# A change to a kernel

A Trainium2 kernel in raw Bass. Each change is traced through the code before it is run; then its result is given, and at the end why.

## The inputs

From the reference program:

~~~python
D_MODEL = 1024
BATCH = 1
SEQ = 256
DEPTH = 1
DEC_BATCH = 8
DEC_SEQ = 8
PAST_LEN = 2048
PAGE_SIZE = 128
GLA_HEADS = 4
GLA_DK = D_MODEL // 8
GLA_DV = D_MODEL // 4
GLA_KEY = GLA_HEADS * GLA_DK
GLA_VAL = GLA_HEADS * GLA_DV
GATE_RANK = 16
GATE_NORMALIZER = 16.0
GLA_CHUNK = 64
RMS_EPS = 1e-6
POOL_GROUPS = 4
POOL_WIDTH = D_MODEL // 2
POOL_GC = POOL_WIDTH // POOL_GROUPS
POOL_WINDOWS = (2, 4, 8, 16)
POOL_WMAX = 16
POOL_BUF = POOL_WMAX - 1
N_EXPERTS = 32
TOP_K = 4
D_FF = D_MODEL
SWIGLU_LIMIT = 7.0
GLU_ALPHA = 1.702
MOE_BLOCK = 128
LN_EPS = 1e-5
DEEPNORM_ALPHA = (2.0 * DEPTH) ** 0.25
DEEPNORM_BETA = (8.0 * DEPTH) ** -0.25
IN_SIZES = (GLA_KEY, GLA_KEY, GLA_VAL, GATE_RANK, GLA_VAL, POOL_WIDTH, D_MODEL, D_MODEL)
N_IN = sum(IN_SIZES)
kernel_name = 'gla_pool_gated_moe_deepnorm_step'
~~~

The reference program's inputs, by name, type and shape:

~~~text
x_prompt: float32 [1, 256, 1024]
x_sample: float32 [8, 8, 1024]
state_gla: float32 [1, 8, 4, 128, 256]
state_pool: float32 [1, 8, 15, 512]
w_in: float32 [1, 1024, 5648]
w_gk2: float32 [1, 16, 512]
b_gk: float32 [1, 512]
gla_norm_w: float32 [1, 256]
w_branch_gla: float32 [1, 1024, 1024]
w_pool_grp: float32 [1, 4, 128, 128]
pool_scale: float32 [1, 512]
w_branch_pool: float32 [1, 512, 1024]
b_gates: float32 [1, 2048]
w_out: float32 [1, 1024, 1024]
ln1_g: float32 [1, 1024]
ln1_b: float32 [1, 1024]
w_router: float32 [1, 1024, 32]
b_router: float32 [1, 32]
w_gu: float32 [1, 32, 1024, 2048]
b_gu: float32 [1, 32, 2048]
w_down: float32 [1, 32, 1024, 1024]
b_down: float32 [1, 32, 1024]
ln2_g: float32 [1, 1024]
ln2_b: float32 [1, 1024]
~~~

## The kernel

This version passes the check below. Parts that the changes do not touch are left out, as marked.

~~~python
from contextlib import ExitStack
import concourse.bass as bass
from concourse import mybir
D = 1024
KC = D // 128
NP, B, L = 256, 8, 8
NS = B * L
NT = NP + NS
HEADS, DK, DV = 4, 128, 256
C = 64
PBUF = 15
NE, TOPK = 32, 4
CAP = 64
PASSES = NT // CAP
RANKS = 24
# ... lines 16 to 18 left out
TILES = [(0, 128), (128, 128), (256, 64)]
ORDER = (2, 0, 1)
RING = 8
HIGH = 8
XLOW = 10
MORE = 4
MORE_AT = 12
SLOTS = (MORE_AT + MORE) // 2
UNIT = 2048
WIDE = 2 * UNIT
PAIR = 2 * WIDE
# ... lines 30 to 37 left out
UP_UNITS, DOWN_UNITS = KC // 2, KC // 4
EXP_UNITS = UP_UNITS + DOWN_UNITS
# ... lines 40 to 65 left out
PERIOD = 4
CST = {}
# ... lines 68 to 70 left out
    CST[_name] = (NCST, _n)
# ... lines 72 to 77 left out
        at, n = CST[name]
# ... lines 79 to 95 left out
    lists = np.stack([ids, (ids // NE) * CAP])
    return c, starts.reshape(128, HEADS * NT), lists.reshape(1, -1)
NID = NE * (PASSES - 1)
# ... lines 99 to 118 left out
CONST = 26624
BGU = CONST + NCST
COLS = BGU + 512
# ... lines 122 to 124 left out
MISC = DEC + 48
ARENA = MISC + 48
# ... lines 127 to 132 left out
RES = 3840
# ... lines 134 to 137 left out
SLOT_T = 8376
WS = 8696
LOW1 = 8704
SG = 9728
HIGH_H = VR
LOW2 = KLT
MX = 14336
RT = 14344
ACTT = 14848
LISTS = ACTT
U1 = 15360
BDR = 15872
GWT = 16896
# ... lines 151 to 160 stand in the diff
    ALU = mybir.AluOpType
    ACT = mybir.ActivationFunctionType
    ds = bass.ds
    with ExitStack() as ctx:
        def sem(name):
            return ctx.enter_context(nc.semaphore(name))
        f32r = mybir.dt.float32r
        with nc.sbuf_tensor("under_x", [128, G], f32), nc.sbuf_tensor("x_alone", [128, KC * NT], f32) as x_alone:
            pass
        with nc.sbuf_tensor("arena_r", [128, ARENA], f32r) as ar_r, \
                nc.sbuf_tensor("ring_r", [128, MORE_AT, UNIT], f32r) as ring_r:
            pass
        ar = ctx.enter_context(nc.sbuf_tensor("arena", [128, ARENA], f32))
        ring = ctx.enter_context(nc.sbuf_tensor("ring", [128, MORE_AT, UNIT], f32))
        with nc.sbuf_tensor("alone_r", [128, WIDE], f32r) as alone_r:
            pass
        alone = ctx.enter_context(nc.sbuf_tensor("alone", [128, WIDE], f32))
        top_idx = ctx.enter_context(nc.sbuf_tensor("top_idx", [128, 8], u32))
        later = ctx.enter_context(nc.sbuf_tensor("later", [1, 2, RANKS], i32))
        n_later = ctx.enter_context(nc.sbuf_tensor("n_later", [1, 8], i32))
        ps = [ctx.enter_context(nc.psum_tensor(f"bank{i}", [128, 512], f32)) for i in range(8)]
        def reg(at, n, *dims, p=128, p0=0):
            v = ar[p0:p0 + p, at:at + n]
            if len(dims) == 1:
                v = v.rearrange("p (a b) -> p a b", a=dims[0])
            if len(dims) == 2:
                v = v.rearrange("p (a b c) -> p a b c", a=dims[0], b=dims[1])
            return v
# ... lines 189 to 191 left out
        ident = cst("ident")
# ... lines 193 to 234 left out
        wr_rows = reg(FOLD + 320, 2 * NE, 2)
        oh1 = reg(OH1, 128)
# ... lines 237 to 244 stand in the diff
        lrt = ar[0:16, KE + 640:KE + 960]
        x_raw = x_alone[:, :].rearrange("p (c t) -> p c t", c=KC)
        bdn_rows = ar[0:3 * NE, BDR:BDR + D]
# ... lines 248 to 251 left out
        cols = reg(COLS, 42)
# ... lines 253 to 261 left out
        actt = reg(ACTT, 512, KC)
        g1 = reg(G1, 512, KC)
        u1 = reg(U1, 512, KC)
        sg = reg(SG, 512, KC)
        hg = reg(G1, 512)
        hu = reg(U1, 512)
        res_parts = (ar_r[:, RES:RES + D], ar_r[:, BDR:BDR + D])
        slot_t = (ar_r[:, SLOT_T:SLOT_T + NT], ar_r[:, GWT:GWT + NT])
        slot_w = reg(WS, 2)
# ... lines 271 to 277 left out
        lists = ar[0:1, LISTS:LISTS + 2 * NID]
# ... lines 279 to 281 left out
        rstd = reg(MISC + 14, 1)
        eps_rms = reg(MISC + 16, 1)
        eps_ln = reg(MISC + 17, 1)
        idxf = reg(MISC + 22, 8)
# ... lines 286 to 298 stand in the diff
        alone_in = sem("alone_in")
        idle_ready = sem("idle_ready")
# ... lines 301 to 309 left out
        ln2_in = sem("ln2_in")
# ... lines 311 to 313 left out
        y_stored = sem("y_stored")
# ... lines 315 to 362 left out
        gwt_ready = sem("gwt_ready")
        lists_ready = sem("lists_ready")
# ... lines 365 to 372 stand in the diff
        later_done = sem("later_done")
        held_again = sem("held_again")
        var_last = sem("var_last")
        std_last = sem("std_last")
        seeded = sem("seeded")
        shift_last = sem("shift_last")
        whitened = sem("whitened")
        gained = sem("gained")
        y_gained = sem("y_gained")
        y_final_0 = sem("y_final_0")
# ... lines 383 to 402 left out
        up_used = sem("up_used")
        down_used = sem("down_used")
# ... lines 405 to 407 left out
        gate_ready = sem("gate_ready")
        swish_ready = sem("swish_ready")
        act_ready = sem("act_ready")
        res_ready = sem("res_ready")
        pieces = sem("pieces")
        added = sem("added")
        blk = sem("blk_step")
# ... lines 415 to 458 left out
        POSITIONS = [XLOW, MORE_AT, MORE_AT + 2, 0, 2, 4, 6, HIGH]
        FIRST_UNITS = [(1, None), (2, None), (0, ("gb", 7)), (3, LAST[MIX_UNITS[-7]]), (4, LAST[MIX_UNITS[-5]]),
# ... lines 461 to 467 stand in the diff
            if pos < 0:
                return alone[:, :]
            s = POSITIONS[pos]
            if s < MORE_AT:
                return ring[:, s:s + 2, :].rearrange("p s n -> p (s n)")
            return reg(MORE_SLOTS + (s - MORE_AT) * UNIT, WIDE)
# ... lines 474 to 483 left out
        def landed(n, m=None):
            if n == LONE:
                return alone_in, 16
            s, value = LANDED[n]
            return filled[s], value if m is None else m * (16 * PERIOD * EXP_UNITS // SLOTS) + value
        def landed_later(pos, b):
            s = POSITIONS[pos]
            return filled[s], b * 16 + 16 * (FILLS[s] + 1)
        def by_chunk(view, t):
            if t == 0:
# ... lines 494 to 501 stand in the diff
            for i in range(2):
                sp.dma_start(x_raw[:, 4 * i:4 * i + 4, :],
                             x_t[:, 4 * i * NT:4 * (i + 1) * NT].rearrange("p (c t) -> p c t", t=NT)).then_inc(x_in[i], 16)
            for n, (kind, i) in enumerate(MIX_UNITS):
                if n == 2:
                    sp.dma_start(wlr, w_lr.rearrange("p (c n) -> p c n", n=16)).then_inc(small_in, 16)
# ... lines 508 to 511 left out
                if n == 0:
                    sp.dma_start(ring[:, 0, 0:UNIT // 2], w_mix[0, :, 0:UNIT // 2]).then_inc(first_half_in, 16)
                    sp.dma_start(ring[:, 0, UNIT // 2:], w_mix[0, :, UNIT // 2:]).then_inc(filled[0], 16)
                else:
                    sp.dma_start(ring[:, n % RING, :], w_mix[n, :, :]).then_inc(filled[n % RING], 16)
                if n == 2 * RING:
                    sp.wait_ge(*full(("v", 3, 2)))
# ... lines 519 to 534 stand in the diff
                       else reg(MORE_SLOTS + (s - MORE_AT) * UNIT, PAIR))
                sp.dma_start(dst, (w_gu if is_up else w_down)[ds(e, 1), j // 2, :, :].rearrange("e p n -> p (e n)"))\
                    .then_inc(filled[s], 16)
            def wait_used(n, m=None):
                was_up, e, j = unit_at(n)
                count = e * (UP_UNITS if was_up else DOWN_UNITS) + j + 1
                if m is not None:
                    count = m * (PERIOD * (UP_UNITS if was_up else DOWN_UNITS)) + count
                sp.wait_ge(up_used if was_up else down_used, count)
# ... lines 544 to 550 stand in the diff
                load_pair(is_up, e if m is None else m * PERIOD + e, j, place(n))
            sp.wait_ge(stored_s, 16 * HEADS)
            sp.wait_ge(stored_p, 16 * HEADS)
            sp.wait_ge(po_ready, 5)
            sp.wait_ge(stored, 16 * 2)
            sp.wait_ge(late_in, 16 * (3 + B))
# ... lines 557 to 562 left out
            with sp.Fori(0, (NE - 3) // PERIOD) as loop:
                m = sp.snap(loop)
                for n in range(FIRST_PAIR, FIRST_PAIR + PERIOD * EXP_UNITS, 2):
# ... lines 566 to 573 stand in the diff
                with sp.Fori(0, count) as b:
                    e = sp.value_load(later[0:1, 1, ds(b, 1)], min_val=0, max_val=NE - 1)
# ... lines 576 to 588 stand in the diff
        @block.gpsimd
        def _(pool):
            pool.wait_ge(filled[1], 16)
            pool.dma_start(starts, c_starts).then_inc(starts_in, 16)
            pool.wait_ge(filled[3], 16)
# ... lines 594 to 618 left out
            for t, (t0, n) in enumerate(TILES):
                src = x_p[0, t0:t0 + n, :] if t < 2 else x_s.rearrange("b s d -> (b s) d")
                pool.dma_start(xr[0:n, t, :], src).then_inc(x_again, 16)
            pool.wait_ge(*full(("grp", 3)))
            pool.dma_start(ln1[0], ln1_g[0:1, :].broadcast_to([128, D])).then_inc(ln1_in, 16)
            pool.dma_start(ln1[1], ln1_b[0:1, :].broadcast_to([128, D])).then_inc(ln1_in, 16)
            pool.wait_ge(*full(("lg", 1)))
# ... lines 626 to 635 stand in the diff
            pool.wait_ge(y_gained, 1)
            nc.gpsimd.tensor_tensor(first, first, ln2[1][:, 0:512], ALU.add).then_inc(y_final_0, 1)
            pool.wait_ge(whitened, 2)
            nc.gpsimd.tensor_tensor(second, second, ln2[0][:, 512:], ALU.mult).then_inc(gained, 1)
            pool.wait_ge(stored, 16 * 2)
            pool.wait_ge(ln2_in, 32)
        @block.tensor
        def _(pe):
            mm = nc.tensor.matmul
# ... lines 645 to 652 left out
            def weights_times(kind, i, rhs, chunks=KC, per_unit=2, between=None):
# ... lines 654 to 657 left out
                f0 = (i % per_unit) * 128
# ... lines 659 to 964 left out
            def expert_up(where, block, gathers=None, between=(), after=(1, 3)):
                for j in range(UP_UNITS):
                    if gathers is not None and j % 2 == 0:
                        pe.wait_ge(xgt_ready, 2 * gathers - 1 + j // 2)
                    pos, landing = where(j)
                    pe.wait_ge(*landing)
                    w = slot_view(pos).rearrange("p (c n) -> p c n", c=2)
                    for c in range(2):
                        for i in range(2):
                            for side in range(2):
                                last = mm(ex[i][side * CAP:(side + 1) * CAP, :],
                                          xgt[:, 2 * j + c, block * CAP:(block + 1) * CAP],
                                          w[:, c, i * D + side * 512:i * D + (side + 1) * 512],
                                          start=j == 0 and c == 0, stop=j == UP_UNITS - 1 and c == 1)
                    last.then_inc(up_used, 1)
                    if between and j in after:
                        between[after.index(j)]()
            def turn_up(idx):
                pe.wait_ge(hg_ready, idx + 1)
                for c in range(4):
                    nc.tensor.transpose(ex[2][:, c * 128:(c + 1) * 128], hg[:, c * 128:(c + 1) * 128], ident)
                pe.wait_ge(hu_ready, idx + 1)
# ... lines 987 to 1003 stand in the diff
                    if j == 0 and between is not None:
                        between()
            def units(is_up, e, m=None):
                def where(j):
                    n = UNIT_SEQ[(is_up, e, j)]
                    return place(n), landed(n, m)
                return where
            def scatter(pair, of_quad, blocks, part):
                pe.wait_ge(res_ready, blocks)
                pe.wait_ge(slot_ready, pair + 1)
                for i in range(3 * part, 3 * part + 3):
                    t, half = i // 2, i % 2
                    t0 = (0, 128, NT - 128)[t]
# ... lines 1017 to 1029 left out
            def down_bias(part):
# ... lines 1031 to 1034 left out
                for i in range(3 * part, 3 * part + 3):
                    t0 = (0, 128, NT - 128)[i // 2]
                    f0 = i % 2 * 512
                    if i >= 3:
# ... lines 1039 to 1051 stand in the diff
                turn_up(e)
                expert_up(units(True, 4 * q + 1, m), 1,
                          between=[turn_weights, lambda: down_bias(0)] if first else [lambda: scatter(2 * quad - 1, 1, e, 0), lambda: scatter(2 * quad - 1, 1, e, 1)])
# ... lines 1055 to 1062 left out
                else:
                    pe.wait_ge(added, 12 * quad - 2)
                    expert_down(e, units(False, 4 * q, m), between=lambda: turn_slots(0))
                turn_up(e + 1)
                def gather_rest():
                    gather_half(1, 1)
# ... lines 1069 to 1074 stand in the diff
                pe.wait_ge(slot_ready, 2 * quad + 1)
                expert_down(e + 1, units(False, 4 * q + 1, m), between=lambda: turn_slots(1))
            def second_pair(q, m=None):
                quad = q if m is None else m + q
# ... lines 1079 to 1081 left out
                expert_up(units(True, 4 * q + 3, m), 3,
                          between=[lambda: scatter(2 * quad, 0, e, 0), lambda: scatter(2 * quad, 0, e, 1)])
# ... lines 1084 to 1093 left out
                expert_down(e + 1, units(False, 4 * q + 3, m))
            def final_pair():
# ... lines 1096 to 1123 stand in the diff
            pe.wait_ge(h_ready, 6)
            last_gather(1)
# ... lines 1126 to 1140 left out
            count = pe.value_load(n_later[0:1, 0:1], min_val=0, max_val=RANKS)
            with pe.If(count > 0):
                pe.sem_inc(pieces, 6)
                with pe.Fori(0, count) as loop:
# ... lines 1145 to 1149 left out
                    expert_up(lambda j: (LATER_AT + j, landed_later(LATER_AT + j, b)), 0, gathers=b + NE // 4 + 2)
                    turn_up(b + NE)
                    expert_down(b + NE, lambda j: (LATER_AT + UP_UNITS + j, landed_later(LATER_AT + UP_UNITS + j, b)))
# ... lines 1153 to 1159 stand in the diff
            steps = [0]
            def link(ins):
                steps[0] += 1
                ins.then_inc(act_step, 1)
                act.wait_ge(act_step, steps[0])
# ... lines 1165 to 1322 left out
            def keep_half(pair, half, count):
                s0 = pair * 128
                act.wait_ge(gathered, 2 * count - 1 + half)
                A(xgt[:, 4 * half:4 * half + 4, s0:s0 + 128], ex[6 + half][:, :].rearrange("p (c s) -> p c s", s=128),
                  ACT.Copy).then_inc(xgt_ready, 1)
            def keep_four(half, count):
                act.wait_ge(gathered, 2 * count - 1 + half)
                for i in range(2):
# ... lines 1331 to 1341 stand in the diff
                    act.wait_ge(act_ready, idx)
                act.wait_ge(up_used, (idx + 1) * UP_UNITS)
                A(hg, ex[0][:, :], ACT.Copy).then_inc(hg_ready, 1)
            def swish(idx):
                act.wait_ge(gate_ready, idx + 1)
                A(sg[:, :, :], g1[:, :, :], ACT.Sigmoid, scale=GLU_ALPHA).then_inc(swish_ready, 1)
            def keep_output(idx, pair, half, count):
                act.wait_ge(slot_ready, count)
                act.wait_ge(down_used, (idx + 1) * DOWN_UNITS)
                p0 = half * CAP
# ... lines 1352 to 1355 left out
            def quad_of_blocks(quad, first=False, last=False):
# ... lines 1357 to 1362 left out
                    keep_half(1, 1, 2)
                keep_slots(0, quad * 2 + 1, (e, e + 1))
# ... lines 1365 to 1391 stand in the diff
                    keep_four(1, quad + 3)
                    swish(e + 3)
# ... lines 1394 to 1404 left out
            with act.Fori(1, NE // 4 - 1) as quad:
                quad_of_blocks(act.snap(quad))
            quad_of_blocks(NE // 4 - 1, last=True)
# ... lines 1408 to 1414 stand in the diff
                    e = act.value_load(later[0:1, 1, ds(b, 1)], min_val=0, max_val=NE - 1)
                    keep_pair(0, b + NE // 4 + 2)
                    keep_slots(0, b + NE // 2 + 1, (e,))
# ... lines 1418 to 1426 stand in the diff
                for half in range(2):
                    A(y[:, 0, half * 512:(half + 1) * 512], held[0][half][:, :], ACT.Identity,
                      scale=rstd2[:, 0:1], bias=shift).then_inc(whitened, 1)
        @block.vector
        def _(dve):
            V = nc.vector
            steps = [0]
            def link(ins):
                steps[0] += 1
                ins.then_inc(dve_step, 1)
                dve.wait_ge(dve_step, steps[0])
# ... lines 1438 to 1525 left out
            for h in range(HEADS):
# ... lines 1527 to 1556 left out
                for b in range(B):
                    name = ("kvs", h, b // 2)
                    ins = V.scalar_tensor_tensor(ss_st[h % 2][:, b, :], ss_st[h % 2][:, b, :], dec[:, h, 4 + b:5 + b],
# ... lines 1560 to 1639 left out
            for i in range(8):
                dve.wait_ge(*full(("bb", i)))
                ins = V.tensor_tensor(gb[:, i, :], gb[:, i, :], bank(("bb", i))[:, 0:NT], ALU.mult)
# ... lines 1643 to 1766 left out
            for half in range(2):
                part = hrow[:, 1, half * 512:(half + 1) * 512]
# ... lines 1769 to 1778 left out
            def make_later(col):
                return V.tensor_tensor(onehot[:, 0, :, 0:CAP], cst("iota64").unsqueeze(1).broadcast_to([128, 3, CAP]),
                                       rank[:, :, ds(col, 1)].broadcast_to([128, 3, CAP]), ALU.is_equal)
            def keep_up(idx):
                if not (isinstance(idx, int) and idx == 0):
# ... lines 1784 to 1790 stand in the diff
                    V.tensor_tensor(dst.rearrange("p (h c) s -> p h c s", h=2),
                                    ex[2 + i][:, :].rearrange("p (c h s) -> p h c s", h=2, s=CAP),
                                    bias.broadcast_to([128, 2, 4, CAP]), ALU.add).then_inc(blk, 1)
                dve.wait_ge(blk, base + 1)
                V.tensor_scalar(g1[:, :, :], g1[:, :, :], LIMIT, None, ALU.min).then_inc(gate_ready, 1)
                dve.wait_ge(blk, base + 2)
                V.tensor_scalar(u1[:, :, :], u1[:, :, :], LIMIT, -LIMIT, ALU.min, ALU.max).then_inc(blk, 1)
                dve.wait_ge(blk, base + 3)
                dve.wait_ge(gate_ready, idx + 1)
# ... lines 1800 to 1808 stand in the diff
                    n = TILES[t][1]
                    dve.wait_ge(pieces, pair * 6 + i + 1)
                    piece = y[0:n, t, half * 512:(half + 1) * 512]
                    V.tensor_tensor(piece, piece, ex[5 + i % 3][128 - n:, :], ALU.add).then_inc(added, 1)
            def low_output(idx, pair, half):
                dve.wait_ge(res_high, idx + 1)
                p0 = half * CAP
                for side in range(2):
                    f0 = side * 512
# ... lines 1818 to 1835 left out
            def quad_of_blocks(quad, first=False, last=False):
# ... lines 1837 to 1854 left out
                if not last:
                    dve.wait_ge(slots_turned, quad * 2 + 2)
                    make_onehot(e + 4, 0)
                    make_onehot(e + 6, 1).then_inc(onehot_ready, 1)
                add_pieces(quad * 2, 0)
                keep_up(e + 3)
# ... lines 1861 to 1875 stand in the diff
            for p in range(1, PASSES):
                last = V.tensor_scalar(rank[:, :, p * NE:(p + 1) * NE], rank[:, :, 0:NE], -float(CAP * p), None, ALU.add)
# ... lines 1878 to 1920 left out
            for r in range(RANKS // 8):
                src = found[:, (r % 2) * NID:(r % 2 + 1) * NID]
                dst = found[:, (1 - r % 2) * NID:(2 - r % 2) * NID]
# ... lines 1924 to 1926 left out
            link(V.tensor_copy(later[0:1, 0, :], top24))
            V.tensor_scalar(later[0:1, 1, :], later[0:1, 0, :], NE - 1, None, ALU.bitwise_and).then_inc(lists_ready, 1)
# ... lines 1929 to 1936 stand in the diff
                quad_of_blocks(dve.snap(quad))
            quad_of_blocks(NE // 4 - 1, last=True)
# ... lines 1939 to 1949 stand in the diff
                    V.memset(part[CAP:, :].bitcast(f32), 0.0)
                with dve.Fori(0, count) as loop:
# ... lines 1952 to 1958 left out
                    low_output(b + NE, 0, 0)
                    add_pieces(b + NE // 2, 0)
# ... lines 1961 to 2005 stand in the diff
def laid_out(given):
    import numpy as np
# ... lines 2008 to 2013 left out
    units = []
# ... lines 2015 to 2021 left out
    laid = [chunks(u) for u in units]
    laid[0] = laid[0].reshape(128, KC, 2, 128).swapaxes(1, 2).reshape(128, UNIT)
    a["w_mix"] = np.stack(laid)
# ... lines 2025 to 2030 stand in the diff
                           a["ln1_g"][0], a["ln1_b"][0]]).reshape(42, 128).T
    a["cols"] = np.concatenate([c_cols, bgu, vecs,
                                np.broadcast_to(a["b_router"][0], (128, NE))], axis=1)
    return a
def kernel(**inputs):
    import numpy as _np
    import concourse.bacc as _bacc
    from concourse import mybir as _mybir
    from concourse.bass_utils import run_bass_kernel_spmd as _run
# ... lines 2040 to 2046 stand in the diff
    for i, shape in enumerate(OUTPUTS):
# ... lines 2048 to 2051 left out
~~~

## The check

Each version is built for the chip and then run in the instruction-level simulator with its race detector on. The run must end, and the outputs must be finite and agree with the reference within bounds. A version can fail by a data race, a semaphore race, a deadlock, NaN or inf, wrong values, a read of memory that it has not written, or a refusal by the build. The simulator fills memory that was never written with NaN and refuses most reads of bytes that still belong to an earlier tile.

## Change 1, to the kernel above

~~~diff
--- before.py
+++ after.py
@@ -151,10 +151,10 @@
 GWR = 17216
 LOW0 = 17408
 MORE_SLOTS = 18432
-LN2 = MORE_SLOTS
+SAMPLE_T = MX + 184
 def build(nc, x_p, x_s, state_gla, state_pool, w_gk2, w_grp,
           ln1_g, ln1_b, w_router, w_gu, w_down, b_down, ln2_g, ln2_b, x_t, w_mix, w_lr,
-          c_cols, c_starts, c_lists, y_p, y_s, ngp, npp, ngs, nps):
+          c_cols, c_starts, c_lists, w_last, y_p, y_s, ngp, npp, ngs, nps):
     f32 = mybir.dt.float32
     i32 = mybir.dt.int32
     u32 = mybir.dt.uint32
@@ -237,8 +237,8 @@
         pool_out_p = ar[0:PBUF, SP + 1024:SP + 1536]
         pool_out_s = ar[0:NS, SS:SS + 512]
         ln1 = (reg(KR, D), reg(BB, D))
-        ln2 = (reg(LN2, D), reg(LN2 + D, D))
-        LN2_FREE = (NE - 1) * UP_UNITS + 3
+        ln2 = (alone[:, 0:D], alone[:, D:2 * D])
+        ln2_both = (alone[:, 2 * D:2 * D + 512], alone[:, 2 * D + 512:3 * D])
         LATER_AT = SLOTS - EXP_UNITS
         wlr = reg(KE, KC * 16, KC)
         wgk2 = ar[0:16, KE + 128:KE + 640]
@@ -286,13 +286,13 @@
         sm = reg(MISC + 30, 3 * TOPK, 3)
         rsum = reg(MISC + 42, 3)
         rstd2 = reg(MISC + 45, 3)
-        lower = reg(MX, 128)
+        sample_t = ar_r[:, SAMPLE_T:SAMPLE_T + 3 * NS]
         st_last = reg(MX + 128, 36, 3, 2)
         mv_last = reg(MX + 164, 6, 3)
         shift = reg(MX + 170, 1)
         top24 = ar[0:1, LISTS + 4 * NID:LISTS + 4 * NID + RANKS]
         low = ar[0:1, LISTS + 4 * NID + RANKS:LISTS + 4 * NID + 2 * RANKS]
-        filled = [sem(f"slot{i}_filled") for i in range(MORE_AT + MORE)]
+        filled = {i: sem(f"slot{i}_filled") for i in [*range(RING), *range(RING, MORE_AT + MORE, 2)]}
         bank_full = [sem(f"bank{i}_full") for i in range(8)]
         bank_free = [sem(f"bank{i}_free") for i in range(8)]
         x_in = [sem(f"x_in{i}") for i in range(2)]
@@ -365,8 +365,12 @@
         yb_full = sem("yb_full")
         yb_used = sem("yb_used")
         y_final = sem("y_final")
-        tail_in = sem("tail_in")
-        lower_ready = sem("lower_ready")
+        tail_in = [sem(f"tail_in{i}") for i in range(2)]
+        sides_zero = sem("sides_zero")
+        ln2_spread = sem("ln2_spread")
+        ln2_kept = sem("ln2_kept")
+        ln2_packed = sem("ln2_packed")
+        last_down = sem("last_down")
         out_high = sem("out_high")
         out_ready = sem("out_ready")
         last_pieces = sem("last_pieces")
@@ -461,7 +465,7 @@
                        (7, LAST[("bb", 1)]), (5, LAST[MIX_UNITS[-3]]), (6, LAST[MIX_UNITS[-1]])]
         MIX_FILLS = [len(range(s, NMIX, RING)) if s < RING else 0 for s in range(MORE_AT + MORE)]
         FIRST_PAIR = LONE + SLOTS + 2
-        LAST_PAIR = NE * EXP_UNITS - 4
+        LAST_PAIR = NE * EXP_UNITS - 8
         def place(n):
             return -1 if n == LONE else (n - (n > LONE)) % SLOTS
         def slot_view(pos):
@@ -494,8 +498,10 @@
                 return view[:, :, 0:NP].rearrange("p h (c i) -> p h c i", i=C)
             return view[:, :, NP:NT].rearrange("p h (c i) -> p h c i", i=L)
         ex = [ps[(i + EX0) % 8] for i in range(8)]
-        held = [(ex[5], ex[6]), (ex[7], ex[0]), (ex[1], ex[3])]
-        ROWS = [slice(0, 128), slice(0, 128), slice(NS, 128)]
+        held = [(ex[5], ex[6]), (ex[7], ex[0])]
+        both = ex[1]
+        HELD = [(ex[5][:, :], 128, 0, 0), (ex[6][:, :], 128, 0, 1), (ex[7][:, :], 128, 1, 0), (ex[0][:, :], 128, 1, 1),
+                (both[0:NS, :], NS, 2, 0), (both[NS:, :], NS, 2, 1)]
         block = ctx.enter_context(nc.Block())
         @block.sync
         def _(sp):
@@ -519,16 +525,12 @@
                     is_up, e, j = unit_at(LONE)
                     sp.dma_start(slot_view(-1), (w_gu if is_up else w_down)[e, j // 2, :, j % 2 * WIDE:(j % 2 + 1) * WIDE])\
                         .then_inc(alone_in, 16)
-            def load_unit(is_up, e, j, pos, halves=False):
+            def load_unit(is_up, e, j, pos):
                 signal = alone_in if pos < 0 else filled[POSITIONS[pos]]
                 dst = slot_view(pos)
                 src = (w_gu if is_up else w_down)[ds(e, 1), j // 2, :, j % 2 * WIDE:(j % 2 + 1) * WIDE]\
                     .rearrange("e p n -> p (e n)")
-                if halves:
-                    sp.dma_start(dst[:, 0:UNIT], src[:, 0:UNIT]).then_inc(signal, 16)
-                    sp.dma_start(dst[:, UNIT:], src[:, UNIT:]).then_inc(tail_in, 16)
-                else:
-                    sp.dma_start(dst, src).then_inc(signal, 16)
+                sp.dma_start(dst, src).then_inc(signal, 16)
             def load_pair(is_up, e, j, pos):
                 s = POSITIONS[pos]
                 dst = (ring[:, s:s + 4, :].rearrange("p s n -> p (s n)") if s < MORE_AT
@@ -544,7 +546,7 @@
             def next_unit(n):
                 wait_used(n - SLOTS - (n - SLOTS <= LONE))
                 is_up, e, j = unit_at(n)
-                load_unit(is_up, e, j, place(n), halves=n == NE * EXP_UNITS - 1)
+                load_unit(is_up, e, j, place(n))
             def next_pair(n, m=None):
                 wait_used(n + 1 - SLOTS, m)
                 is_up, e, j = unit_at(n)
@@ -566,8 +568,15 @@
                     next_pair(n, m)
             for n in range(FIRST_PAIR + (NE - 3) // PERIOD * PERIOD * EXP_UNITS, LAST_PAIR + 2, 2):
                 next_pair(n)
-            for n in range(LAST_PAIR + 2, NE * EXP_UNITS):
+            for n in range(LAST_PAIR + 2, NE * EXP_UNITS - 2):
                 next_unit(n)
+            for half in range(2):
+                n = NE * EXP_UNITS - 2 + half
+                wait_used(n - SLOTS)
+                dst = slot_view(place(n))
+                sp.dma_start(dst[:, 0:UNIT], w_last[:, 2 * half * UNIT:(2 * half + 1) * UNIT])\
+                    .then_inc(filled[POSITIONS[place(n)]], 16)
+                sp.dma_start(dst[:, UNIT:], w_last[:, (2 * half + 1) * UNIT:(2 * half + 2) * UNIT]).then_inc(tail_in[half], 16)
             sp.wait_ge(lists_ready, 1)
             count = sp.value_load(n_later[0:1, 0:1], min_val=0, max_val=RANKS)
             with sp.If(count > 0):
@@ -576,13 +585,14 @@
                     sp.wait_ge(down_used, b * DOWN_UNITS + NE * DOWN_UNITS)
                     for j in range(EXP_UNITS):
                         load_unit(j < UP_UNITS, e, j if j < UP_UNITS else j - UP_UNITS, LATER_AT + j)
-            for t, half, done, count in ((0, 0, y_final_0, 1), (1, 0, y_final, 1), (1, 1, y_final, 2),
-                                         (0, 1, y_final_0, 2), (2, 0, y_final, 3), (2, 1, y_final, 4)):
-                t0, n = TILES[t]
+            for t, half, done, count in ((0, 0, y_final_0, 1), (1, 0, y_final, 1), (1, 1, y_final, 2), (0, 1, y_final_0, 2)):
                 f0 = half * 512
-                dst = y_p[0, t0:t0 + n, :] if t < 2 else y_s.rearrange("b s d -> (b s) d")
                 sp.wait_ge(done, count)
-                sp.dma_start(dst[:, f0:f0 + 512], y[ROWS[t], t, f0:f0 + 512]).then_inc(y_stored, 16)
+                sp.dma_start(y_p[0, t * 128:(t + 1) * 128, f0:f0 + 512], y[:, t, f0:f0 + 512]).then_inc(y_stored, 16)
+            sp.wait_ge(y_final, 3)
+            for half in range(2):
+                sp.dma_start(y_s.rearrange("b s d -> (b s) d")[:, half * 512:(half + 1) * 512],
+                             y[half * NS:(half + 1) * NS, 2, 0:512]).then_inc(y_stored, 16)
             sp.wait_ge(y_stored, 16 * 6)
             sp.wait_ge(stored_s, 16 * 4)
             sp.wait_ge(stored_p, 16 * 4)
@@ -626,10 +636,13 @@
             pool.dma_start(lists, c_lists).then_inc(late_in, 16)
             for i in range(3):
                 pool.dma_start(bdn_rows[i * NE:(i + 1) * NE, :], b_down[0, :, :]).then_inc(bdn_in, 16)
-            pool.wait_ge(up_used, LN2_FREE)
-            pool.dma_start(ln2[0], ln2_g[0:1, :].broadcast_to([128, D])).then_inc(ln2_in, 16)
-            pool.dma_start(ln2[1], ln2_b[0:1, :].broadcast_to([128, D])).then_inc(ln2_in, 16)
-            pool.wait_ge(ln2_in, 32)
+            pool.dma_start(y[NS:NS + 1, 2, :], ln2_g[0:1, :]).then_inc(ln2_in, 16)
+            pool.dma_start(y[NS + 32:NS + 33, 2, :], ln2_b[0:1, :]).then_inc(ln2_in, 16)
+            pool.wait_ge(ln2_kept, 4)
+            for i in range(4):
+                rows = slice(i % 2 * NS, (i % 2 + 1) * NS)
+                nc.gpsimd.tensor_copy(ln2_both[i // 2][rows, :], ln2[i // 2][rows, i % 2 * 512:(i % 2 + 1) * 512])                    .then_inc(ln2_packed, 1)
+                pool.wait_ge(ln2_packed, i + 1)
             first, second = y[:, 0, 0:512], y[:, 0, 512:]
             pool.wait_ge(whitened, 1)
             nc.gpsimd.tensor_tensor(first, first, ln2[0][:, 0:512], ALU.mult).then_inc(y_gained, 1)
@@ -987,17 +1000,15 @@
                 for c in range(4):
                     last = nc.tensor.transpose(ex[3][:, c * 128:(c + 1) * 128], hu[:, c * 128:(c + 1) * 128], ident)
                 last.then_inc(turned, 1)
-            def expert_down(idx, where, between=None, out=ex[4], halves=False):
+            def expert_down(idx, where, between=None):
                 pe.wait_ge(act_ready, idx + 1)
                 for j in range(DOWN_UNITS):
                     pos, landing = where(j)
                     pe.wait_ge(*landing)
                     w = slot_view(pos).rearrange("p (c n) -> p c n", c=4)
                     for c in range(4):
-                        if halves and j == DOWN_UNITS - 1 and c == 2:
-                            pe.wait_ge(tail_in, 16)
                         for side in range(2):
-                            last = mm(out[side * CAP:(side + 1) * CAP, :], actt[:, 4 * j + c, :],
+                            last = mm(ex[4][side * CAP:(side + 1) * CAP, :], actt[:, 4 * j + c, :],
                                       w[:, c, side * 512:(side + 1) * 512], start=j == 0 and c == 0,
                                       stop=j == DOWN_UNITS - 1 and c == 3)
                     last.then_inc(down_used, 1)
@@ -1039,13 +1050,47 @@
                         pe.wait_ge(yb_used, i - 2)
                     mm(ex[5 + i % 3][:, :], gwt[:, t0:t0 + 128], bdn_parts[:, f0:f0 + 512],
                        start=True, stop=True).then_inc(yb_full, 1)
-            def hold_output(pieces_held, stop):
-                for i in pieces_held:
-                    t, half = i // 2, i % 2
-                    n = TILES[t][1]
-                    last = mm(held[t][half][:, :], ident if t < 2 else lower[0:NS, :], y[0:n, t, half * 512:(half + 1) * 512],
-                              start=True, stop=stop)
+            def spread_row(i):
+                p0 = NS + 32 * i
+                if i == 0:
+                    pe.wait_ge(ln2_in, 32)
+                    pe.wait_ge(added, 12 * (NE // PERIOD - 1))
+                else:
+                    pe.wait_ge(ln2_kept, 2)
+                for half in range(2):
+                    at = CONST + CST["ones"][0]
+                    mm(ex[6 + half][:, :], ar[p0:p0 + 1, at:at + 128], y[p0:p0 + 1, 2, half * 512:(half + 1) * 512],
+                       start=True, stop=True).then_inc(ln2_spread, 1)
+            def hold_output():
+                for out, n, t, half in HELD:
+                    last = mm(out, ident[0:n, 0:n], y[0:n, t, half * 512:(half + 1) * 512], start=True, stop=True)
                 return last
+            def down_by_columns(j):
+                half, part = divmod(j, 2)
+                n = NE * EXP_UNITS - 2 + half
+                if part:
+                    pe.wait_ge(tail_in[half], 16)
+                else:
+                    pe.wait_ge(*landed(n))
+                w = slot_view(place(n))[:, part * UNIT:(part + 1) * UNIT].rearrange("p (c n) -> p c n", c=4)
+                for c in range(4):
+                    for side in range(2):
+                        last = mm(ex[2 + half][side * CAP:(side + 1) * CAP, 0:256], g1[:, 4 * part + c, :],
+                                  w[:, c, side * 256:(side + 1) * 256], start=part == 0 and c == 0, stop=part == 1 and c == 3)
+                if part:
+                    last.then_inc(last_down, 1)
+                    pe.wait_ge(last_down, half + 1)
+                    pe.sem_inc(down_used, 1)
+            def last_scatter(half):
+                for a, done in ((0, out_high), (1, out_ready)):
+                    pe.wait_ge(done, 2 * half + 2)
+                    for t in range(3):
+                        bank_t = held[t][half] if t < 2 else both
+                        w = slot_t[1][:, t * 128:(t + 1) * 128] if t < 2 else sample_t[:, (1 - half) * NS:(1 - half) * NS + 128]
+                        last = mm(bank_t[:, :], w, res_parts[a][:, half * 512:(half + 1) * 512],
+                                  start=False, stop=a == 1, skip_group_check=True)
+                        if a == 1 and (t < 2 or half == 1):
+                            last.then_inc(last_pieces, 1)
             def first_pair(q, m=None, first=False):
                 quad = q if m is None else m + q
                 e = 4 * quad
@@ -1069,6 +1114,8 @@
                     turn_slots(0)
                 if first:
                     expert_up(units(True, 2), 2, gathers=2, between=[gather_rest], after=(1,))
+                elif m is None:
+                    expert_up(units(True, 4 * q + 2), 2, between=[lambda: spread_row(0), lambda: spread_row(1)], after=(0, 2))
                 else:
                     expert_up(units(True, 4 * q + 2, m), 2)
                 pe.wait_ge(res_ready, e + 1)
@@ -1096,28 +1143,20 @@
                 pair, e = NE // 2 - 1, NE - 2
                 turn_up(e)
                 pe.wait_ge(slot_ready, pair + 1)
+                pe.wait_ge(ln2_kept, 4)
                 expert_up(units(True, e + 1), 3, between=[lambda: scatter(pair - 1, 0, e, 0), lambda: scatter(pair - 1, 0, e, 1)], after=(1, 2))
                 pe.wait_ge(act_ready, e + 1)
                 turn_up(e + 1)
-                def hold_one():
-                    pe.wait_ge(added, 6 * pair)
-                    pe.wait_ge(lower_ready, 1)
-                    pe.wait_ge(gate_ready, e + 2)
-                    pe.wait_ge(blk, 4 * e + 6)
-                    hold_output(range(5, 6), True)
-                expert_down(e, units(False, e), between=hold_one)
-                expert_down(e + 1, units(False, e + 1), out=ex[2], halves=True)
+                expert_down(e, units(False, e))
+                pe.wait_ge(act_ready, e + 2)
+                for j in range(3):
+                    down_by_columns(j)
                 pe.wait_ge(res_ready, e + 1)
-                pe.wait_ge(seeded, 5)
-                for half in range(2):
-                    for a, done in ((0, out_high), (1, out_ready)):
-                        pe.wait_ge(done, half + 1)
-                        for t in range(3):
-                            t0 = (0, 128, NT - 128)[t]
-                            last = mm(held[t][half][:, :], slot_t[1][:, t0:t0 + 128], res_parts[a][:, half * 512:(half + 1) * 512],
-                                      start=False, stop=a == 1, skip_group_check=True)
-                            if a == 1:
-                                last.then_inc(last_pieces, 1)
+                pe.wait_ge(seeded, 6)
+                pe.wait_ge(sides_zero, 1)
+                down_by_columns(3)
+                last_scatter(0)
+                last_scatter(1)
             pe.wait_ge(oh1_ready, 1)
             pe.wait_ge(h_ready, 5)
             last_gather(0)
@@ -1153,7 +1192,7 @@
                     scatter(b + NE // 2, 0, b + NE + 1, 0)
                     scatter(b + NE // 2, 0, b + NE + 1, 1)
                 pe.wait_ge(later_done, 1)
-                hold_output(range(6), True).then_inc(held_again, 1)
+                hold_output().then_inc(held_again, 1)
         @block.scalar
         def _(act):
             A = nc.scalar.activation
@@ -1331,11 +1370,14 @@
                     c0 = 4 * half + 2 * i
                     last = A(xgt[:, c0:c0 + 2, :], ex[6 + i][:, :].rearrange("p (c s) -> p c s", s=256), ACT.Copy)
                 last.then_inc(xgt_ready, 1)
-            def keep_slots(pair, count, experts):
+            def keep_slots(pair, count, experts, last=False):
                 act.wait_ge(slots_turned, count)
                 for half, e in enumerate(experts):
                     p0 = half * CAP
                     A(slot_w[p0:p0 + CAP, pair:pair + 1], ex[5][p0:p0 + CAP, ds(NT + e, 1)], ACT.Copy)
+                if last:
+                    act.wait_ge(sides_zero, 1)
+                    A(sample_t[:, NS:2 * NS], ex[5][:, NP:NT], ACT.Copy)
                 A(slot_t[pair], ex[5][:, 0:NT], ACT.Copy).then_inc(slot_ready, 1)
             def keep_gate(idx):
                 if not (isinstance(idx, int) and idx == 0):
@@ -1365,27 +1407,32 @@
                 keep_output(e, 0, 0, quad * 2 + 1)
                 if not first:
                     swish(e + 1)
+                if last:
+                    for i in range(4):
+                        act.wait_ge(ln2_spread, i + 1)
+                        A(alone[:, i * 512:(i + 1) * 512], ex[6 + i % 2][:, :], ACT.Copy).then_inc(ln2_kept, 1)
                 keep_gate(e + 2)
-                keep_slots(1, quad * 2 + 2, (e + 2, e + 3))
+                keep_slots(1, quad * 2 + 2, (e + 2, e + 3), last)
                 keep_output(e + 1, 0, 1, quad * 2 + 1)
                 swish(e + 2)
                 keep_gate(e + 3)
                 if last:
                     act.wait_ge(added, 6 * (NE // 2 - 1))
-                    for i in range(5):
-                        t, half = i // 2, i % 2
-                        n = TILES[t][1]
+                    for i, (out, n, t, half) in enumerate(HELD):
                         if i == 3:
                             act.wait_ge(hg_ready, NE)
                         elif i == 4:
                             act.wait_ge(hu_ready, NE)
-                        A(held[t][half][ROWS[t], :], y[0:n, t, half * 512:(half + 1) * 512], ACT.Copy).then_inc(seeded, 1)
+                        A(out, y[0:n, t, half * 512:(half + 1) * 512], ACT.Copy).then_inc(seeded, 1)
                     swish(e + 3)
                     keep_output(e + 2, 1, 0, quad * 2 + 2)
-                    act.wait_ge(down_used, NE * DOWN_UNITS)
-                    for side in range(2):
-                        A(res_parts[0][CAP:, side * 512:(side + 1) * 512], ex[2][side * CAP:(side + 1) * CAP, :],
-                          ACT.Copy, scale=slot_w[CAP:, 1:2]).then_inc(out_high, 1)
+                    A(rstd, eps_ln, ACT.Sqrt)
+                    for half in range(2):
+                        act.wait_ge(last_down, half + 1)
+                        for side in range(2):
+                            f0 = half * 512 + side * 256
+                            A(res_parts[0][CAP:, f0:f0 + 256], ex[2 + half][side * CAP:(side + 1) * CAP, 0:256],
+                              ACT.Copy, scale=slot_w[CAP:, 1:2]).then_inc(out_high, 1)
                 else:
                     keep_four(0, quad + 3)
                     keep_output(e + 2, 1, 0, quad * 2 + 2)
@@ -1408,7 +1455,7 @@
             act.wait_ge(lists_ready, 1)
             count = act.value_load(n_later[0:1, 0:1], min_val=0, max_val=RANKS)
             with act.If(count > 0):
-                act.wait_ge(out_ready, 2)
+                act.wait_ge(out_ready, 4)
                 act.sem_inc(res_high, 1)
                 with act.Fori(0, count) as loop:
                     b = act.snap(loop)
@@ -1418,9 +1465,9 @@
                     keep_gate(b + NE)
                     swish(b + NE)
                     keep_output(b + NE, 0, 0, b + NE // 2 + 1)
-            for t, rows in enumerate(ROWS):
+            for t in range(3):
                 act.wait_ge(var_last, t + 1)
-                A(rstd2[rows, t:t + 1], mv_last[rows, t, 1:2], ACT.Sqrt, bias=eps_ln[rows]).then_inc(std_last, 1)
+                A(rstd2[:, t:t + 1], mv_last[:, t, 1:2], ACT.Sqrt, bias=eps_ln).then_inc(std_last, 1)
                 if t != 1:
                     continue
                 act.wait_ge(shift_last, 1)
@@ -1784,7 +1831,7 @@
                     dve.wait_ge(act_ready, idx)
                 dve.wait_ge(up_used, (idx + 1) * UP_UNITS)
                 V.tensor_copy(hu, ex[1][:, :]).then_inc(hu_ready, 1)
-            def gated(idx, e, base, actt_read=None):
+            def gated(idx, e, base, out=actt):
                 dve.wait_ge(turned, idx + 1)
                 for i, dst in ((0, g1), (1, u1)):
                     bias = bgu[:, 8 * i:8 * i + 8, ds(e, 1)].rearrange("p (h c) a -> p h c a", h=2)
@@ -1800,9 +1847,7 @@
                 V.scalar_tensor_tensor(u1[:, :, :], u1[:, :, :], 1.0, g1[:, :, :], ALU.add, ALU.mult).then_inc(blk, 1)
                 dve.wait_ge(blk, base + 4)
                 dve.wait_ge(swish_ready, idx + 1)
-                if actt_read is not None:
-                    dve.wait_ge(down_used, actt_read)
-                V.tensor_tensor(actt[:, :, :], u1[:, :, :], sg[:, :, :], ALU.mult).then_inc(act_ready, 1)
+                V.tensor_tensor(out[:, :, :], u1[:, :, :], sg[:, :, :], ALU.mult).then_inc(act_ready, 1)
             def add_pieces(pair, part):
                 for i in range(3 * part, 3 * part + 3):
                     t, half = i // 2, i % 2
@@ -1861,15 +1906,17 @@
                 add_pieces(quad * 2, 1)
                 if not last:
                     low_output(e + 2, 1, 0)
-                gated(e + 3, e + 3, e * 4 + 12, actt_read=(e + 3) * DOWN_UNITS if last else None)
+                gated(e + 3, e + 3, e * 4 + 12, out=g1 if last else actt)
                 if last:
                     low_output(e + 2, 1, 0)
-                    for side in range(2):
-                        f0 = side * 512
-                        dve.wait_ge(out_high, side + 1)
-                        V.scalar_tensor_tensor(res_parts[1][CAP:, f0:f0 + 512], ex[2][side * CAP:(side + 1) * CAP, :],
-                                               slot_w[CAP:, 1:2], res_parts[0][CAP:, f0:f0 + 512],
-                                               ALU.mult, ALU.subtract).then_inc(out_ready, 1)
+                    for half in range(2):
+                        for side in range(2):
+                            f0 = half * 512 + side * 256
+                            dve.wait_ge(out_high, 2 * half + side + 1)
+                            V.scalar_tensor_tensor(res_parts[1][CAP:, f0:f0 + 256],
+                                                   ex[2 + half][side * CAP:(side + 1) * CAP, 0:256],
+                                                   slot_w[CAP:, 1:2], res_parts[0][CAP:, f0:f0 + 256],
+                                                   ALU.mult, ALU.subtract).then_inc(out_ready, 1)
                 else:
                     keep_up(e + 4)
                     low_output(e + 3, 1, 1)
@@ -1929,8 +1976,7 @@
             dve.wait_ge(lists_ready, 1)
             dve.sem_inc(freed(("cnt",)), 1)
             make_onehot(2, 1).then_inc(onehot_ready, 1)
-            V.memset(lower[0:NS, 0:NS], 0.0)
-            V.tensor_copy(lower[0:NS, NS:], ident[0:NS, 0:NS]).then_inc(lower_ready, 1)
+            V.memset(sample_t.bitcast(f32), 0.0).then_inc(sides_zero, 1)
             keep_up(0)
             quad_of_blocks(0, first=True)
             with dve.Fori(1, NE // 4 - 1) as quad:
@@ -1939,11 +1985,9 @@
             count = dve.value_load(n_later[0:1, 0:1], min_val=0, max_val=RANKS)
             with dve.If(count > 0):
                 dve.wait_ge(slots_turned, NE // 2)
-                dve.wait_ge(last_pieces, 6)
-                for i in range(6):
-                    t, half = i // 2, i % 2
-                    n = TILES[t][1]
-                    V.tensor_copy(y[0:n, t, half * 512:(half + 1) * 512], held[t][half][ROWS[t], :]).then_inc(added, 1)
+                dve.wait_ge(last_pieces, 5)
+                for out, n, t, half in HELD:
+                    V.tensor_copy(y[0:n, t, half * 512:(half + 1) * 512], out).then_inc(added, 1)
                 dve.sem_inc(res_ready, 1)
                 V.memset(onehot[:, 0, :, CAP:].bitcast(f32), 0.0)
                 for part in res_parts:
@@ -1961,45 +2005,44 @@
                     add_pieces(b + NE // 2, 1)
                 V.memset(res_parts[1][CAP:, 0:8].bitcast(f32), 0.0).then_inc(later_done, 1)
                 dve.wait_ge(held_again, 1)
-            dve.wait_ge(ln2_in, 32)
-            for t, rows in enumerate(ROWS):
-                dve.wait_ge(last_pieces, t + 1)
-                V.bn_stats(st_last[rows, t, 0, :], held[t][0][rows, :])
-            for t, rows in enumerate(ROWS):
-                dve.wait_ge(last_pieces, t + 4)
-                link(V.bn_stats(st_last[rows, t, 1, :], held[t][1][rows, :]))
-                V.bn_aggr(mv_last[rows, t, :], st_last[rows, t, :, :]).then_inc(var_last, 1)
-                if t == 1:
-                    dve.wait_ge(var_last, 1)
-                    dve.wait_ge(std_last, 1)
-                    link(V.reciprocal(rstd2[:, 0:1], rstd2[:, 0:1]))
-                    V.scalar_tensor_tensor(shift, mv_last[:, 0, 0:1], -1.0, rstd2[:, 0:1], ALU.mult, ALU.mult)\
-                        .then_inc(shift_last, 1)
+            for half in range(2):
+                for t in range(2):
+                    dve.wait_ge(last_pieces, 2 * half + t + 1)
+                    stat = V.bn_stats(st_last[:, t, half, :], held[t][half][:, :])
+                    if half:
+                        link(stat)
+                        V.bn_aggr(mv_last[:, t, :], st_last[:, t, :, :]).then_inc(var_last, 1)
+            dve.wait_ge(var_last, 1)
+            dve.wait_ge(std_last, 1)
+            link(V.reciprocal(rstd2[:, 0:1], rstd2[:, 0:1]))
+            V.scalar_tensor_tensor(shift, mv_last[:, 0, 0:1], -1.0, rstd2[:, 0:1], ALU.mult, ALU.mult)\
+                .then_inc(shift_last, 1)
+            dve.wait_ge(last_pieces, 5)
+            link(V.bn_stats(st_last[:, 2, 0, :], both[:, :]))
+            V.tensor_copy(st_last[0:NS, 2, 1, :], st_last[NS:, 2, 0, :])
+            link(V.tensor_copy(st_last[NS:, 2, 1, :], st_last[0:NS, 2, 0, :]))
+            V.bn_aggr(mv_last[:, 2, :], st_last[:, 2, :, :]).then_inc(var_last, 1)
             def over(t, half):
                 f0 = half * 512
-                rows = ROWS[t]
-                return V.scalar_tensor_tensor(y[rows, t, f0:f0 + 512], held[t][half][rows, :], mv_last[rows, t, 0:1],
-                                              ln2[0][rows, f0:f0 + 512], ALU.subtract, ALU.mult)
-            def finished(t):
-                rows = ROWS[t]
-                for half in range(2):
-                    f0 = half * 512
-                    V.scalar_tensor_tensor(y[rows, t, f0:f0 + 512], y[rows, t, f0:f0 + 512], rstd2[rows, t:t + 1],
-                                           ln2[1][rows, f0:f0 + 512], ALU.mult, ALU.add).then_inc(y_final, 1)
+                src, gain = (held[t][half], ln2[0][:, f0:f0 + 512]) if t < 2 else (both, ln2_both[0])
+                return V.scalar_tensor_tensor(y[:, t, f0:f0 + 512], src[:, :], mv_last[:, t, 0:1], gain, ALU.subtract, ALU.mult)
+            def finished(t, half):
+                f0 = half * 512
+                V.scalar_tensor_tensor(y[:, t, f0:f0 + 512], y[:, t, f0:f0 + 512], rstd2[:, t:t + 1],
+                                       ln2[1][:, f0:f0 + 512] if t < 2 else ln2_both[1], ALU.mult, ALU.add).then_inc(y_final, 1)
+            dve.wait_ge(ln2_packed, 4)
             dve.wait_ge(var_last, 2)
             over(1, 0)
             over(1, 1)
             dve.wait_ge(var_last, 3)
-            over(2, 0)
-            last = over(2, 1)
-            link(last)
+            link(over(2, 0))
             dve.wait_ge(std_last, 3)
-            V.reciprocal(rstd2[:, 1:2], rstd2[:, 1:2])
-            link(V.reciprocal(rstd2[ROWS[2], 2:3], rstd2[ROWS[2], 2:3]))
-            finished(1)
+            link(V.reciprocal(rstd2[:, 1:3], rstd2[:, 1:3]))
+            finished(1, 0)
+            finished(1, 1)
             dve.wait_ge(gained, 1)
             V.tensor_tensor(y[:, 0, 512:], y[:, 0, 512:], ln2[1][:, 512:], ALU.add).then_inc(y_final_0, 1)
-            finished(2)
+            finished(2, 0)
 INPUTS = ["x_prompt", "x_sample", "state_gla", "state_pool", "w_gk2", "w_pool_grp",
           "ln1_g", "ln1_b", "w_router", "w_gu", "w_down", "b_down", "ln2_g", "ln2_b"]
 OUTPUTS = [(1, NP, D), (B, L, D), (1, 1, HEADS, DK, DV), (1, 1, PBUF, 512), (1, B, HEADS, DK, DV), (1, B, PBUF, 512)]
@@ -2025,6 +2068,7 @@
     a["w_lr"] = chunks(w_in[:, COL0["lr"]:COL0["lr"] + 16])
     a["w_gu"] = a["w_gu"].reshape(NE, UP_UNITS // 2, 4, 128, 2 * D).swapaxes(2, 3).reshape(NE, UP_UNITS // 2, 128, PAIR)
     a["w_down"] = a["w_down"].reshape(NE, DOWN_UNITS // 2, 8, 128, D).swapaxes(2, 3).reshape(NE, DOWN_UNITS // 2, 128, PAIR)
+    a["w_last"] = a["w_down"][NE - 1, 0].reshape(128, KC, 2, 512).swapaxes(1, 2).reshape(128, PAIR)
     c_cols, a["starts"], a["lists"] = constants()
     bgu = a["b_gu"][0].reshape(NE, 16, 128).transpose(2, 1, 0).reshape(128, 512)
     vecs = np.concatenate([a["b_gates"][0], a["b_gk"][0], a["gla_norm_w"][0], a["pool_scale"][0],
@@ -2040,7 +2084,7 @@
     nc = _bacc.Bacc("TRN2", target_bir_lowering=False, num_devices=1, dynamic_dma_scratch_size=2048)
     arrays, args = {}, []
     laid = laid_out(inputs)
-    named = [(n, _np.ascontiguousarray(laid[n])) for n in INPUTS + ["x_t", "w_mix", "w_lr", "cols", "starts", "lists"]]
+    named = [(n, _np.ascontiguousarray(laid[n])) for n in INPUTS + ["x_t", "w_mix", "w_lr", "cols", "starts", "lists", "w_last"]]
     for name, a in named:
         arrays[f"in_{name}"] = a
         args.append(nc.dram_tensor(f"in_{name}", a.shape, _mybir.dt.from_np(a.dtype), kind="ExternalInput").ap())
~~~

### Trace

1. The hunks, in order.
- `SAMPLE_T` = 14520 replaces `LN2`; new input `w_last`.
- `ln2` moves to `alone[:, 0:2048]`, `ln2_both` to 2048:3072.
- `sample_t` (float32r, 192 columns) replaces `lower`; `filled` drops keys 9, 11, 13, 15.
- Semaphores: seven new, two removed.
- `LAST_PAIR` goes from 188 to 184.
- `both = ex[1]` holds both sample halves; `HELD` lists six pieces.
- Sync: `halves` removed, four `w_last` loads, new output stores.
- GpSimd: gain and bias rows into `y[64]` and `y[96]` of tile 2, four packing copies.
- Tensor: `spread_row`, `hold_output`, `down_by_columns`, `last_scatter`, new `final_pair`.
- Scalar: `sample_t` copy, `alone` copies, six seeds, a spare `Sqrt`, quartered `out_high`.
- Vector: `gated(out=g1)`, quartered `out_ready`, memset, new final norm.
- Host: layout of `w_last`.

2. Space and semaphores. `sample_t` spans 14520 to 14712, above `shift` (14506) and below `ACTT` (14848). `RT` = 14344 lies under it. The lines that size and use `RT` are left out. `alone` has 4096 columns and 3072 are used. `POSITIONS` is 10, 12, 14, 0, 2, 4, 6, 8, all keys of the new dict. The semaphore total grows by 7 − 2 − 4 = 1. The full total cannot be formed from the printed lines.

3. Loads. The pair at 184 has place 183 % 8 = 7, slot 8, covering slots 8 to 11. Units 186 to 189 load singly. Units 190 and 191 take places 5 and 6 (slots 4 and 6) after `wait_used(182)` and `wait_used(183)`, the counts `next_unit` used for them. Each still adds 16 to `filled` once, and each `tail_in[half]` has one DMA. The lines that build `LANDED` and `FILLS` are left out.

4. Is `w_last` read as laid out? The host order is (half, chunk, 512). Part p of half h starts at (2h+p)·2048 and holds chunks 4p to 4p+3 of 512 columns. `down_by_columns` pairs `w[:, c, side*256:...]` with `g1[:, 4*part+c, :]`. The readers use `f0 = half*512 + side*256`, the same column. The two sides write different quadrants of `ex[2+half]`, so their `start` flags do not clear each other.

5. `g1` as activation. The vector write waits `swish_ready` 32, after the Sigmoid has read `g1`, and `turned` 32 covers the transposes of `hg`. `pe.wait_ge(act_ready, e + 2)` = 32 orders the tensor read. It also follows the reads of `ex[2]` and `ex[3]` in `gated` (`blk`), freeing both banks. `actt` is not rewritten during `expert_down(30)`, so the dropped `actt_read` guard has nothing left to guard.

6. `spread_row`. Operands are fp32 SBUF, one partition at 64 or 96; the Trainium skill, "TensorE: Matmul & The Clock Gate", lists 0/32/64/96 as tile positions. Different row tiles of one tiling mode must not write one bank and quadrant together. Row 0 waits `ln2_in` 32 and `added` 84 = 14·6, all pieces of pair 13 read out of `ex[5..7]`. Row 1 waits `ln2_kept` 2, and the next scatter follows `ln2_kept` 4. Can `ln2_kept` 2 hang? The scalar engine first needs `keep_output(28)` and `swish(29)`. Those need the down of expert 28 and `turn_up(e + 1)`, both issued before `expert_up` of expert 30. No cycle forms. The width of `"ones"`, the calls of `first_pair`, and the definition and earlier users of `y[64:, 2]` are left out.

7. Packing. Scalar copies i = 0..3 fill gain low, gain high, bias low, bias high. They follow `ln2_spread`, raised by matmuls that complete after the early reads of `alone`. GpSimd waits `ln2_kept` 4 and copies within the same partitions: rows 0:64 take columns 0:512, rows 64:128 take 512:1024. Each copy is waited for. `dve.wait_ge(ln2_packed, 4)` precedes every vector read of `ln2` and `ln2_both`.

8. Seeds and written-bits. The Trainium skill, "PSUM — Partial Sum Buffer", states that scalar writes leave the bits alone and that `start=False` adds only where a bit is set. `ex[0]` and `ex[1]` were written on 128 partitions × 512 columns by `expert_up` of expert 31. `ex[6]` and `ex[7]` are rewritten by the scatter of pair 14 after the spread. Seeds wait `added` 90, `hg_ready` 32 (i = 3) and `hu_ready` 32 (i = 4, and so i = 5). `seeded` reaches 6, the count the tensor engine waits for.

9. `last_scatter`. The memset zeroes all 192 columns; the scalar copy into 64:128 waits `sides_zero` and precedes the `slot_ready` increment that `final_pair` waits for (16). Half 0 uses columns 64:192, so rows 0:64 of `both` receive the samples and rows 64:128 receive zero. Half 1 uses columns 0:128, the reverse. This matches `HELD`. Waits of 2 and 4 on `out_high` and `out_ready` match four increments each, and `res_ready` 31 covers rows 0:64 of `res_parts`. `last_pieces` counts `ex[5]`, `ex[7]`, `ex[6]`, `ex[0]`, `both`: 1 to 5, as the vector waits `2*half+t+1` and 5 expect.

10. `down_used`. It reaches 62 on a matmul of expert 30. The two `pe.sem_inc` follow `pe.wait_ge(last_down, half + 1)`, and matmuls complete in program order, so 63 and 64 come after 62. The scalar engine reads `ex[2]` while the tensor engine writes `ex[3]`. In one bank the vector read of a side follows `out_high`, while the scalar engine has moved to other quadrants.

11. Final norm. `bn_stats` on `both` is linked. The two copies swap the halves' statistics. The first has no semaphore of its own, but the wait on the linked second copy's increment covers it too. `std_last` 1 needs only `var_last` 1; `shift_last` is raised before `var_last` 3. The scalar engine reads `ex[5]` and `ex[6]` while the vector engine reads `ex[1]`, `ex[7]`, `ex[0]`. `over(2, 0)` overwrites the gain and bias rows in `y` long after `ln2_spread`. `y_final` ends at 3, and six stores give 96.

12. Overflow branch. Six copies still add 6 to `added`, after `last_pieces` 5. `hold_output` writes `both[0:64]` and `both[64:]` from the same row tile into separate quadrants. The spare `Sqrt` reads the constant `eps_ln` and writes `rstd`, which no printed line reads afterwards.

13. Weighing. No printed line shows a certain fault. The possible ones, ranked by when they would be met: a build refusal of the matmul at partition 96 or of one more semaphore, then a race of the early DMA into `y[64:, 2]` or of the memset over `RT`, all resting on lines left out. The riskiest new access is the spread into `ex[6]` and `ex[7]`, closed by `pe.wait_ge(added, 12 * (NE // PERIOD - 1))` and `pe.wait_ge(ln2_kept, 4)`. The version is expected to pass.

Verdict before the run: it passes the check (chance of passing: 60 in 100).

### Result

The version passed the check. It also gave the right result on a Trainium2 chip.

## Why change 1 passed

A near version failed with a data race:

~~~text
RaceCondition: Serialization hazard (Pool instruction with Q7 core 0 reading SBUF partitions 64-79 then Pool instruction with Q7 core 4 reading SBUF partitions 64-79): the earlier instruction is Pool instruction #45 and engine Pool is only synchronized with Pool instructions through #4 when the current instruction issues; two Q7 cores both reading, or both writing, the same 16 SBUF partitions at the same time can corrupt data and hang the Pool engine (seen on trn2 hardware). Make the Pool engine wait for the earlier instruction's completion before it issues the current one.
Earlier instruction:
[cut]
~~~

From that version to this one:

~~~diff
--- before.py
+++ after.py
@@ -640,7 +640,8 @@
             pool.dma_start(y[NS + 32:NS + 33, 2, :], ln2_b[0:1, :]).then_inc(ln2_in, 16)
             pool.wait_ge(ln2_kept, 4)
-            for i in range(2):
-                nc.gpsimd.tensor_copy(ln2_both[i][0:NS, :], ln2[i][0:NS, 0:512])
-                nc.gpsimd.tensor_copy(ln2_both[i][NS:, :], ln2[i][NS:, 512:]).then_inc(ln2_packed, 1)
+            for i in range(4):
+                rows = slice(i % 2 * NS, (i % 2 + 1) * NS)
+                nc.gpsimd.tensor_copy(ln2_both[i // 2][rows, :], ln2[i // 2][rows, i % 2 * 512:(i % 2 + 1) * 512])                    .then_inc(ln2_packed, 1)
+                pool.wait_ge(ln2_packed, i + 1)
             first, second = y[:, 0, 0:512], y[:, 0, 512:]
             pool.wait_ge(whitened, 1)
@@ -2030,5 +2031,5 @@
                 V.scalar_tensor_tensor(y[:, t, f0:f0 + 512], y[:, t, f0:f0 + 512], rstd2[:, t:t + 1],
                                        ln2[1][:, f0:f0 + 512] if t < 2 else ln2_both[1], ALU.mult, ALU.add).then_inc(y_final, 1)
-            dve.wait_ge(ln2_packed, 2)
+            dve.wait_ge(ln2_packed, 4)
             dve.wait_ge(var_last, 2)
             over(1, 0)
~~~

The narrowest place is the GpSimd packing of `ln2_both`: four `tensor_copy` instructions that alternate between rows 0:64 and rows 64:128 of `alone`. The message states the rule: two Q7 cores both reading, or both writing, the same 16 SBUF partitions at once can corrupt data and hang the engine. It names core 0 and core 4 on partitions 64-79.

The near version issued the copies with no wait between them. The message is cut before it prints the pair. Likely the earlier one is `tensor_copy(ln2_both[i][NS:, :], ln2[i][NS:, 512:])`, which starts at partition 64 and so seems to run on core 0. The later one, on core 4, likely spans all 128 partitions, such as the `tensor_tensor` on `first`; its `whitened` wait comes from the scalar engine and orders nothing among Pool instructions.

In this version `pool.wait_ge(ln2_packed, i + 1)` follows every copy, including the last. The vector wait rises from 2 to 4 to match four increments.

The Trainium skill, "GPSIMD Engine Reference", says consecutive Pool instructions are no barrier between cores. On trn2 this has been seen to corrupt data and hang the engine, as the message says; no chip run of the near version is shown.

The trace in hindsight. Step 7 decided it with "Each copy is waited for", but never asked why: it noted "within the same partitions" and missed the hazard between Q7 cores that those waits close.

Steps 2, 3 and 6 rested on left-out lines: `RT`, the semaphore total, `LANDED`, `FILLS`, `"ones"` and earlier users of `y[64:, 2]`. Step 12's "no printed line reads afterwards" leans on them too. The result settles step 13's doubts: the build accepted the matmul at partition 96 and the extra semaphore, and no race was reported on `y[64:, 2]` or `RT`. Whether the overflow branch of step 12 ran is not shown.

To carry over. When a change adds GpSimd compute instructions on a partition range that does not start at 0, check that the Pool engine waits for their completion before it issues a GpSimd instruction in which another Q7 core reads, or writes, the same 16 partitions as they do, even if both only read.
